# A change to a kernel

A Trainium2 kernel in Tile for eight cores. Each change is traced through the code before it is run; then its result is given, and at the end why.

## The inputs

From the reference program:

~~~python
D_MODEL = 1024
BATCH = 1
SEQ = 512
DEPTH = 1
D_PLE = 256
M_HEADS = 4
M_QK = 128
M_V = 256
M_WIDTH = M_HEADS * M_V
M_CHUNK = 64
CONV_W = 4
A_HEADS = 8
A_DH = 64
A_WIDTH = A_HEADS * A_DH
IDX_HEADS = 8
IDX_DH = 64
TOPK_MAX = 256
Q_BLOCK = 128
REL_BUCKETS = 32
REL_MAX_DIST = 128
D_MIX = M_WIDTH + A_WIDTH
EPS = 1e-6
PROJ_SIZES = [
    M_HEADS * M_QK,
    M_HEADS * M_QK,
    M_WIDTH,
    M_WIDTH,
    M_WIDTH,
    2 * M_HEADS,
    A_WIDTH,
    A_WIDTH,
    A_WIDTH,
    A_WIDTH,
    IDX_HEADS * IDX_DH,
    IDX_DH,
    IDX_HEADS,
]
PROJ_TOTAL = int(sum(PROJ_SIZES))
SPLIT_POINTS = [int(v) for v in np.cumsum(PROJ_SIZES)[:-1]]
kernel_name = "hybrid_mlstm_dsa_parallel_heads"
_drawn_inputs = setup_float32
def setup_float32(seed: int = 0) -> dict:
    key = jax.random.key(0)
    ks = jax.random.split(key, 16)
    f32 = jnp.float32
    x = jax.random.normal(ks[0], (BATCH, SEQ, D_MODEL), f32)
    p = jax.random.normal(ks[1], (DEPTH, BATCH, SEQ, D_PLE), f32)
    w_in = jax.random.normal(ks[2], (DEPTH, D_MODEL, PROJ_TOTAL), f32) * D_MODEL ** -0.5
    i_bias = 0.1 * jax.random.normal(ks[3], (DEPTH, M_HEADS), f32)
    f_bias = jnp.linspace(3.0, 6.0, M_HEADS, dtype=f32)[None] + 0.1 * jax.random.normal(ks[4], (DEPTH, M_HEADS), f32)
    b_gate = jnp.concatenate([i_bias, f_bias], axis=-1)
    conv_w = jax.random.normal(ks[5], (DEPTH, CONV_W, 2 * M_HEADS * M_QK), f32) * CONV_W ** -0.5
    w_out = jax.random.normal(ks[6], (DEPTH, D_MIX, D_MODEL), f32) * D_MIX ** -0.5
    norm_in = 1.0 + 0.1 * jax.random.normal(ks[7], (DEPTH, D_MODEL), f32)
    m_norm = 1.0 + 0.1 * jax.random.normal(ks[8], (DEPTH, M_WIDTH), f32)
    rel_bias = 0.5 * jax.random.normal(ks[9], (REL_BUCKETS, A_HEADS), f32)
    w_ple = jax.random.normal(ks[10], (DEPTH, D_PLE, D_MODEL), f32) * D_PLE ** -0.5
    w_ple_gate = jax.random.normal(ks[11], (DEPTH, D_MODEL, D_MODEL), f32) * D_MODEL ** -0.5
    norm_final = 1.0 + 0.1 * jax.random.normal(ks[12], (D_MODEL,), f32)
    return {"x": x, "p": p, "w_in": w_in, "b_gate": b_gate, "conv_w": conv_w, "w_out": w_out,
            "norm_in": norm_in, "m_norm": m_norm, "rel_bias": rel_bias, "w_ple": w_ple,
            "w_ple_gate": w_ple_gate, "norm_final": norm_final}
def setup_float32(seed=0):
    import zlib
    import numpy as np
    out = dict(_drawn_inputs(seed))
    spreads = {}
    factors = {}
    for name, (base, spread) in spreads.items():
        noise = np.random.default_rng([zlib.crc32(name.encode()), seed]).standard_normal(out[name].shape)
        drawn = base * np.exp(spread * noise) if base else spread * noise
        out[name] = __import__('jax').numpy.asarray(drawn.astype(out[name].dtype))
    for name, factor in factors.items():
        out[name] = (out[name] * factor).astype(out[name].dtype)
    return out
def setup_inputs():
    return {k: jnp.asarray(v).astype(jnp.bfloat16) for k, v in setup_float32(0).items()}
~~~

## The kernel

This version passes the check below.

~~~python
import math
import numpy as np
from concourse import mybir
import concourse.bass as bass
from concourse.libnrt import PhysicalAddress, logical_to_physical_core_id
from concourse.replica_groups import get_cc_xor_peer_info
f32 = mybir.dt.float32
bf = mybir.dt.bfloat16
ALU = mybir.AluOpType
AF = mybir.ActivationFunctionType
AX = mybir.AxisListType
ET = mybir.EngineType
CORES = ("core_a", "core_b", "hbm")
EPS = 1e-6
BIG = 1e30
GRP = [list(range(8))]
def input_shard_spec():
    return {"p": (None, None, CORES, None), "x": (None, CORES, None), "m_norm": (None, CORES)}
def _bf16(a):
    import ml_dtypes
    return np.ascontiguousarray(a.astype(ml_dtypes.bfloat16))
def _constants():
    p = np.arange(128)
    rowsel = np.zeros((12, 4, 128))
    for i in range(4):
        for part in range(3):
            rowsel[part * 4 + i, i, :] = 1.0
    dist = np.maximum(511 - np.arange(1024), 0)
    lg = np.log(np.maximum(dist, 1).astype(np.float32) / np.float32(16))
    large = 16 + (lg / np.float32(math.log(8.0)) * np.float32(16)).astype(np.int32)
    bucket = np.where(dist < 16, dist, np.minimum(large, 31))
    onehot = (np.arange(32)[:, None] == bucket[None, 320:576]).astype(np.float64)
    onehot[31, :] -= 1.0
    half = p // 64
    t = p % 64
    mask = np.zeros((8, 128, 256))
    for c in range(8):
        s = half[:, None] * 256 + np.arange(256)[None, :]
        mask[c] = np.where(s <= (c * 64 + t)[:, None], 0.0, -BIG)
    return _bf16(onehot), _bf16(mask), _bf16(rowsel.reshape(12, 512))
def kernel(tc, ins, outs):
    nc = tc.nc
    V, S, G, T = nc.vector, nc.scalar, nc.gpsimd, nc.tensor
    oh_np, mask_np, rs_np = _constants()
    oh_d = nc.inline_tensor(oh_np, name="k_oh")
    mask_d = nc.inline_tensor(mask_np, name="k_mask")
    rs_d = nc.inline_tensor(rs_np, name="k_rs")
    win = ins["w_in"][0]
    x_d = ins["x"][0]
    with tc.sbuf_pool(name="sb", bufs=1) as sb, \
            tc.sbuf_pool(name="wk", bufs=2) as wk, \
            tc.psum_pool(name="ps", bufs=4) as ps, \
            tc.tile_pool(name="dr", bufs=1, space=bass.MemoryType.DRAM) as drp:
        def mm_tile(shape, dt=f32, name="mm"):
            return ps.tile(shape, dt, name=name, tag="mm", bufs=3)
        def ms_tile(shape, dt=f32, name="ms"):
            return ps.tile(shape, dt, name=name, tag="ms", bufs=1)
        def lg_tile(shape, dt=f32, name="lg"):
            return ps.tile(shape, dt, name=name, tag="lg", bufs=4)
        def st(shape, name, dt=bf):
            return sb.tile(shape, dt, name=name)
        def dma(out, in_):
            return nc.sync.dma_start(out=out, in_=in_)
        def wload(tile_ap, off, n, k0=0, k1=8):
            return dma(tile_ap, win[128 * k0:128 * k1, bass.ds(off, n)].rearrange("(k p) n -> p k n", p=128))
        ikr = st([128, 8, 64], "ikr")
        uT = st([128, 8, 512], "uT")
        uTv = uT[:].rearrange("p k (r t) -> p k r t", r=8)
        qr = st([128, 8, 64], "qr")
        kr = st([128, 9, 512], "kr")
        vr = st([128, 8, 4, 64], "vr")
        azr = st([128, 8, 64], "azr")
        hr = st([128, 8, 2, 64], "hr")
        mxr = st([1, 8, 64], "mxr")
        qkx = st([128, 2, 512], "qkx")
        evs = [st([128, 8, 256], "ev%d" % f) for f in range(2)]
        wrm = st([128, 512], "wrm")
        V.memset(wrm[:], 0.0)
        V.memset(qr[:], 0.0)
        V.memset(evs[0][:], 0.0)
        ones_b = st([128, 128], "ones_b")
        G.memset(ones_b[:], 1.0)
        ident_t = st([128, 128], "ident")
        G.affine_select(out=ident_t[:], in_=ones_b[:], pattern=[[-1, 128]], compare_op=ALU.is_equal, fill=0.0, base=0, channel_multiplier=1)
        G.memset(evs[1][:], 0.0)
        ident = ident_t[:]
        def after(inst, dep):
            tc.add_manual_dep(inst.ins, dep.ins.name, mybir.DependencyInfo(mybir.DependencyClass.Sync, mybir.DependencyReason.DATA), reason="queue order")
        with tc.manual_schedule(engines={ET.PE, ET.Activation, ET.DVE, ET.Pool, ET.SP}), \
                tc.collective(replica_groups=GRP, shared_outs=[ikr[:], uT[:], qr[:], kr[:], vr[:], azr[:], hr[:], mxr[:], qkx[:]] + [e[:] for e in evs], sems=12) as cc:
            s_ik, s_u, s_q, s_k, s_v, s_z, s_h, s_m, s_x, s_l, *s_os = cc.sems
            local = nc.gpsimd.remote_dma_broadcast_local_sem_inc
            def bc(*a, **k):
                return cc.remote_dma_broadcast_einops(*a, local_sem=s_l, **k)
            def token():
                return G.memset(tokt[:], 0.0)
            x2 = st([128, 512], "x2")
            dma(x2[:], x_d.rearrange("t (d f) -> d t f", d=2))
            gn8 = st([8, 128], "gn8")
            dma(gn8[:], ins["norm_in"][0].rearrange("(k p) -> k p", p=128))
            wik = st([128, 8, 72], "wik")
            dma(wik[:], win[:, 6664:6736].rearrange("(k p) n -> p k n", p=128))
            wiq = st([128, 8, 512], "wiq")
            for q in range(4):
                dma(wiq[:, 2 * q:2 * q + 2, :], win[256 * q:256 * q + 256, 6152:6664].rearrange("(k p) n -> p k n", p=128))
            pid = nc.sync.partition_id()
            head = pid // 2
            gpid = nc.gpsimd.partition_id()
            ghead = gpid // 2
            maskc = st([128, 256], "maskc")
            dma(maskc[:], mask_d[bass.ds(pid, 1), :, :].rearrange("a p f -> (a p) f"))
            oh = st([32, 256], "oh")
            dma(oh[:], oh_d[:, :])
            rb = st([32, 8], "rb")
            dma(rb[:], ins["rel_bias"][:, :])
            w2 = st([128, 8, 128], "w2")
            wload(w2[:, 0:4, 0:64], pid * 64 + 4104, 64, 0, 4)
            wload(w2[:, 0:4, 64:128], pid * 64 + 4616, 64, 0, 4)
            S.preload_act_table_set("natural_log_exp_and_others")
            tokt = st([128, 1], "tokt", f32)
            ceps1 = st([128, 1], "ceps1", f32)
            G.memset(ceps1[:], EPS)
            iqbd = st([128, 4, 2, 64], "iqbd")
            G.memset(iqbd[:], 0.0)
            pair_t = st([128, 2, 64], "pair_b")
            G.affine_select(out=pair_t[:], in_=ones_b[:].rearrange("p (a b) -> p a b", a=2), pattern=[[0, 2], [-1, 64]], compare_op=ALU.is_equal, fill=0.0, base=0, channel_multiplier=1)
            G.affine_select(out=pair_t[:], in_=pair_t[:], pattern=[[0, 2], [-1, 64]], compare_op=ALU.not_equal, fill=1.0, base=-64, channel_multiplier=1)
            delta = pair_t[:, 0, :]
            Lx = st([128, 129], "Lx", f32)
            G.memset(Lx[:, 0:1], 3e38)
            mrg = st([128, 130], "mrg", f32)
            G.memset(mrg[:, 129:130], -0.1 * BIG)
            def warm(n):
                wp = mm_tile([128, 512], name="wp")
                for _ in range(n):
                    T.matmul(wp[:], lhsT=wrm[:, 0:128], rhs=wrm[:], start=True, stop=True)
            warm(5)
            tp = mm_tile([128, 4, 2, 64], bf, name="tp")
            for c in range(4):
                T.transpose(tp[:, c, :, :].rearrange("p a b -> p (a b)"), x2[:, 128 * c:128 * c + 128], ident)
            sqT = st([128, 4, 2, 64], "sqT")
            S.activation(out=sqT[:], in_=tp[:], func=AF.Square)
            gcp = ms_tile([128, 8], bf, name="gcp")
            T.transpose(gcp[:], gn8[:], ident[0:8, 0:8])
            gcol = st([128, 8], "gcol", f32)
            V.tensor_copy(gcol[:], gcp[:])
            xg = st([128, 8, 64], "xg")
            V.tensor_tensor(out=xg[:].rearrange("p (d c) t -> p c d t", d=2), in0=tp[:], in1=gcol[:].rearrange("p (d c) -> p c d", d=2).unsqueeze(3).broadcast_to([128, 4, 2, 64]), op=ALU.mult)
            ssp = ms_tile([128, 64], name="ssp")
            warm(1)
            for n_ in range(8):
                T.matmul(ssp[:], lhsT=ones_b[:], rhs=sqT[:, n_ // 2, n_ % 2, :], start=n_ == 0, stop=n_ == 7)
            rstd = st([128, 64], "rstd", f32)
            S.activation(out=rstd[:], in_=ssp[:], func=AF.Ln, scale=1.0 / 1024, bias=ceps1[:])
            S.activation(out=rstd[:], in_=rstd[:], func=AF.Exp, scale=-0.5)
            warm(4)
            uTo = st([128, 8, 64], "uTo")
            for hf in range(2):
                V.tensor_tensor(out=uTo[:, 4 * hf:4 * hf + 4, :], in0=xg[:, 4 * hf:4 * hf + 4, :], in1=rstd[:].unsqueeze(1).broadcast_to([128, 4, 64]), op=ALU.mult)
            ikp = mm_tile([128, 64], name="ikp")
            for k in range(8):
                for d in range(2):
                    T.matmul(ikp[64 * d:64 * d + 64, :], lhsT=wik[:, k, 0:64], rhs=uTo[:, k, :], start=k == 0, stop=k == 7)
            iko = st([128, 64], "iko")
            S.activation(out=iko[:], in_=ikp[:], func=AF.Copy)
            n_ik = bc(ikr[:], iko[:], remote_sem=s_ik, repeat="R p f -> S p R f")
            n_u = bc(uTv, uTo[:], remote_sem=s_u, repeat="R p k f -> S p k R f")
            tok_u = token()
            cc.wait_inc(s_ik, n_ik, acquire=[ikr[:]])
            cc.wait_inc(s_u, n_u, acquire=[uT[:]])
            iwp = ms_tile([128, 4], name="iwp")
            for k in range(8):
                for d in range(2):
                    T.matmul(iwp[64 * d:64 * d + 64, :], lhsT=uTo[:, k, :], rhs=wik[:, k, 64 + d::2], start=k == 0, stop=k == 7)
            iqp = mm_tile([128, 4, 64], name="iqp")
            for k in range(8):
                for j in range(4):
                    T.matmul(iqp[:, j, :], lhsT=wiq[:, k, 128 * j:128 * j + 128], rhs=uTo[:, k, :], start=k == 0 and j == 0, stop=k == 7, skip_group_check=True)
            iws = st([128, 4], "iws", f32)
            V.tensor_scalar(out=iws[:], in0=iwp[:], scalar1=float(64 ** -0.5 * 8 ** -0.5), scalar2=None, op0=ALU.mult)
            wsel = st([128, 4, 64], "wsel")
            V.tensor_tensor(out=wsel[:], in0=delta.unsqueeze(1).broadcast_to([128, 4, 64]), in1=iws[:].unsqueeze(2).broadcast_to([128, 4, 64]), op=ALU.mult)
            S.activation(out=iqbd[0:64, :, 0, :], in_=iqp[0:64], func=AF.Copy)
            V.tensor_copy(iqbd[64:128, :, 1, :], iqp[64:128])
            after(wload(w2[:, 4:8, 0:64], pid * 64 + 4104, 64, 4, 8), tok_u)
            wload(w2[:, 4:8, 64:128], pid * 64 + 4616, 64, 4, 8)
            wv = st([128, 8, 200], "wv")
            dma(wv[:, :, 192:200], win[:, 4096:4104].rearrange("(k p) n -> p k n", p=128))
            for k0 in (0, 4):
                wload(wv[:, k0:k0 + 4, 0:128], pid * 128 + 1024, 128, k0, k0 + 4)
                wload(wv[:, k0:k0 + 4, 128:192], pid * 64 + 5128, 64, k0, k0 + 4)
            bg = st([128, 8], "bg")
            dma(bg[:], ins["b_gate"][0:1, :].to_broadcast([128, 8]))
            wz = st([128, 8, 128], "wz")
            wload(wz[:], pid * 128 + 3072, 128)
            small = st([5, 128], "small")
            dma(small[0:4, :], ins["conv_w"][0][:, bass.ds(head * 128 + (pid % 2) * 512, 128)])
            dma(small[4:5, :], ins["m_norm"][:, :])
            rsl = st([12, 4, 128], "rsl")
            dma(rsl[:].rearrange("p a b -> p (a b)"), rs_d[:, :])
            wqk = st([128, 8, 128], "wqk")
            wload(wqk[:], head * 128 + (pid % 2) * 512, 128)
            w3 = st([128, 8, 64], "w3")
            wo_ = st([128, 8, 128], "wo_")
            bdr = drp.tile([8, 256], bf, name="bdr")
            bias = st([128, 4, 640], "bias")
            b0 = bdr[:]
            po = st([64, 256], "po")
            wple = st([128, 2, 1024], "wple")
            wout = st([128, 12, 1024], "wout")
            wg = st([128, 8, 1024], "wg")
            gfin = st([128, 512], "gfin")
            sel_t = st([128, 2, 2, 64], "sel")
            G.affine_select(out=sel_t[:], in_=ones_b[:].unsqueeze(1).broadcast_to([128, 2, 128]).rearrange("p j (a b) -> p j a b", a=2), pattern=[[-64, 2], [0, 2], [-1, 64]], compare_op=ALU.is_equal, fill=0.0, base=0, channel_multiplier=1)
            sel = sel_t[:].rearrange("p j a b -> p j (a b)")
            ones_f = st([128, 128], "ones_f", f32)
            G.memset(ones_f[:], 1.0)
            tri_t = st([128, 128], "tri", f32)
            G.affine_select(out=tri_t[:], in_=ones_f[:], pattern=[[1, 128]], compare_op=ALU.is_ge, fill=0.0, base=0, channel_multiplier=-1)
            zer = st([128, 512], "zer", f32)
            G.memset(zer[:], 0.0)
            swap_t = st([128, 128], "swap", f32)
            G.affine_select(out=swap_t[:], in_=zer[:, 0:128], pattern=[[-1, 128]], compare_op=ALU.not_equal, fill=1.0, base=64, channel_multiplier=1)
            G.affine_select(out=swap_t[:], in_=swap_t[:], pattern=[[-1, 128]], compare_op=ALU.not_equal, fill=1.0, base=-64, channel_multiplier=1)
            flip_t = st([128, 128], "flip")
            G.affine_select(out=flip_t[:], in_=zer[:, 0:128], pattern=[[1, 128]], compare_op=ALU.not_equal, fill=1.0, base=-63, channel_multiplier=1)
            G.affine_select(out=flip_t[:], in_=flip_t[:], pattern=[[1, 128]], compare_op=ALU.not_equal, fill=1.0, base=-191, channel_multiplier=1)
            flip, tri, swap = flip_t[:], tri_t[:], swap_t[:]
            pair = st([128, 128], "pair", f32)
            G.tensor_copy(pair[:], pair_t[:].rearrange("p a b -> p (a b)"))
            mhalf = st([128, 1], "mhalf", f32)
            G.memset(mhalf[:], -0.5)
            pad = st([128, 515], "pad")
            G.memset(pad[:, 0:3], 0.0)
            qkscale = st([128, 1], "qkscale", f32)
            G.memset(qkscale[0:64], 0.125)
            G.memset(qkscale[64:128], 1.0)
            c1e18 = st([128, 1], "c1e18", f32)
            G.memset(c1e18[:], 1e-18)
            ceps = st([128, 1], "ceps", f32)
            G.memset(ceps[:], float(math.log(EPS)))
            k256 = st([1, 128], "k256")
            G.memset(k256[:], 256.0)
            G.memset(bias[:], 0.0)
            rel = st([128, 4, 512], "rel")
            for j in range(4):
                qk = lg_tile([128, 512], name="qk")
                T.matmul(qk[:], lhsT=iqbd[:, j, :, :], rhs=ikr[:], start=True, stop=True)
                if j % 2 == 0:
                    S.activation(out=rel[:, j, :], in_=qk[:], func=AF.Relu)
                else:
                    V.tensor_scalar(out=rel[:, j, :], in0=qk[:], scalar1=0.0, scalar2=None, op0=ALU.max)
            scp = mm_tile([128, 256], name="scp")
            for j in range(4):
                for hf in range(2):
                    T.matmul(scp[64 * hf:64 * hf + 64, :], lhsT=wsel[:, j, :], rhs=rel[:, j, 256 * hf:256 * hf + 256], start=j == 0, stop=j == 3)
            sc0 = st([128, 256], "sc0", f32)
            V.tensor_tensor(out=sc0[:], in0=scp[:], in1=maskc[:], op=ALU.add)
            scw = st([128, 256], "scw", f32)
            marks = []
            def topk(r0, r1):
                for r in range(r0, r1):
                    src = sc0 if r == 0 else scw
                    marks.append(V.max(out=Lx[:, 1 + 8 * r:9 + 8 * r], in_=src[:]))
                    if r < 15:
                        V.match_replace(out=scw[:], in_to_replace=Lx[:, 1 + 8 * r:9 + 8 * r], in_values=src[:], imm_value=-3e38)
            topk(0, 14)
            bsb = st([8, 256], "bsb")
            bp = mm_tile([8, 256], name="bp")
            T.matmul(bp[:], lhsT=rb[:], rhs=oh[:], start=True, stop=True)
            S.activation(out=bsb[:], in_=bp[:], func=AF.Copy)
            def proj(w, name, m=128):
                pt = mm_tile([m, 512], name=name)
                for k in range(8):
                    T.matmul(pt[:], lhsT=w[:, k, :], rhs=uT[:, k, :], start=k == 0, stop=k == 7)
                return pt
            def wpart(t, name, a, b):
                return dma(t[:, a:b, :], ins[name][0][128 * a:128 * b, :].rearrange("(k p) n -> p k n", p=128))
            p2 = proj(w2, "p2")
            qkT = st([128, 512], "qkT")
            S.activation(out=qkT[:], in_=p2[:], func=AF.Copy, scale=qkscale[:])
            qs = qkT[0:64, :].rearrange("p (s f) -> p s f", s=8)
            for arm in tc.SwitchCoreId([ET.Pool], n=128):
                par = arm.logical & 1
                hs = slice(64 * par, 64 * par + 64)
                n_q = bc(qr[hs], qs, remote_sem=s_q, rearrange="R p S f -> S p R f")
                n_k = bc(kr[hs, 1 - par:9 - par, :], qkT[64:128, :], remote_sem=s_k, repeat="R p f -> S p R f")
            tok_k = token()
            after(dma(bdr[:], bsb[:]), tok_k)
            wload(w3[:], pid * 64 + 5640, 64)
            wload(wo_[:], pid * 128 + 2048, 128)
            cc.wait_inc(s_q, n_q, acquire=[qr[:]])
            cc.wait_inc(s_k, n_k, acquire=[kr[:]])
            vm = st([128, 4, 192], "vm")
            gi = st([128, 4, 2], "gi", f32)
            g8 = st([128, 4, 8], "g8", f32)
            pvs = [lg_tile([128, 200], name="pv") for _ in range(4)]
            for k in range(8):
                for i in range(4):
                    T.matmul(pvs[i][:], lhsT=uT[:, k, 128 * i:128 * i + 128], rhs=wv[:, k, :], start=k == 0, stop=k == 7)
            for i in range(4):
                S.activation(out=g8[:, i, :], in_=pvs[i][:, 192:200], func=AF.Copy)
            colp = ms_tile([128, 16], bf, name="colp")
            T.transpose(colp[:, 0:5], small[:, :], ident[0:5, 0:5])
            cols = st([128, 5], "cols", f32)
            S.activation(out=cols[:], in_=colp[:, 0:5], func=AF.Copy)
            G.tensor_tensor(out=gi[:].unsqueeze(3), in0=g8[:].rearrange("p i (a h) -> p i a h", a=2)[:, :, :, bass.ds(ghead, 1)],
                            in1=bg[:].rearrange("p (a h) -> p a h", a=2)[:, :, bass.ds(ghead, 1)].unsqueeze(1).broadcast_to([128, 4, 2, 1]), op=ALU.add)
            S.activation(out=vm[:, 0, :], in_=pvs[0][:, 0:192], func=AF.Copy)
            fabs = st([128, 4], "fabs", f32)
            S.activation(out=fabs[:], in_=gi[:, :, 1], func=AF.Abs)
            S.activation(out=vm[:, 1, :], in_=pvs[1][:, 0:192], func=AF.Copy)
            S.activation(out=fabs[:], in_=fabs[:], func=AF.Exp, scale=-1.0)
            lf = st([128, 4], "lf", f32)
            S.activation(out=lf[:], in_=gi[:, :, 1], func=AF.Relu, scale=-1.0)
            S.activation(out=fabs[:], in_=fabs[:], func=AF.Ln, bias=1.0)
            S.preload_act_table_set("silu_and_others")
            G.tensor_tensor(out=lf[:], in0=lf[:], in1=fabs[:], op=ALU.add)
            pl = st([128, 3], "pl", f32)
            G.tensor_copy(pl[:, 0:1], lf[:, 0:1])
            for q in (1, 2):
                G.tensor_tensor(out=pl[:, q:q + 1], in0=pl[:, q - 1:q], in1=lf[:, q:q + 1], op=ALU.add)
            pz = proj(wz, "pz")
            bp_ = ms_tile([128, 4], name="bcum")
            T.matmul(bp_[:], lhsT=tri, rhs=lf[:], start=True, stop=False, skip_group_check=True)
            T.matmul(bp_[:, 1:4], lhsT=ones_f[:], rhs=pl[:], start=False, stop=True, skip_group_check=True)
            ab = st([128, 2, 4], "ab", f32)
            ab_i = S.activation(out=ab[:, 1, :], in_=bp_[:], func=AF.Copy, scale=-1.0)
            for i in (2, 3):
                vm_i = S.activation(out=vm[:, i, :], in_=pvs[i][:, 0:192], func=AF.Copy)
            for d in range(2):
                i_ = dma(bias[64 * d:64 * d + 64, :, bass.ds(pid * 64, 192)], bass.AP(tensor=b0.tensor, offset=b0.offset + 256 * d, ap=[[1, 64], [512, 4], [1, 192]]))
                if d == 0:
                    after(i_, ab_i)
            dma(po[:], ins["p"][0, 0])
            wpart(wout, "w_out", 8, 10)
            sz = st([128, 512], "sz")
            S.activation(out=sz[:], in_=pz[:], func=AF.Silu)
            G.tensor_tensor(out=ab[:, 0, :], in0=gi[:, :, 0], in1=ab[:, 1, :], op=ALU.subtract)
            abv = ab[:, 0, :]
            parts = st([128, 3, 4], "parts")
            res = st([128, 2, 4], "res", f32)
            G.tensor_copy(parts[:, 0, :], abv)
            G.tensor_tensor(out=res[:, 0, :], in0=abv, in1=parts[:, 0, :], op=ALU.subtract)
            G.tensor_copy(parts[:, 1, :], res[:, 0, :])
            G.tensor_tensor(out=res[:, 1, :], in0=res[:, 0, :], in1=parts[:, 1, :], op=ALU.subtract)
            G.tensor_copy(parts[:, 2, :], res[:, 1, :])
            n_v = bc(vr[:], vm[:, :, 128:192], remote_sem=s_v, repeat="R p a f -> S p R a f")
            cc.wait_inc(s_v, n_v, acquire=[vr[:]])
            lnc = st([128, 4], "lnc", f32)
            G.tensor_scalar(out=lnc[:], in0=ab[:, 0, :], scalar1=float(math.log(128 ** -0.5)), scalar2=None, op0=ALU.add)
            diag = st([128, 4, 128], "diag")
            G.tensor_tensor(out=diag[:], in0=ident.unsqueeze(1).broadcast_to([128, 4, 128]),
                            in1=cols[:, 0:4].unsqueeze(2).broadcast_to([128, 4, 128]), op=ALU.mult)
            mn4 = st([128, 1], "mn4", f32)
            G.tensor_scalar(out=mn4[:], in0=cols[:, 4:5], scalar1=0.5, scalar2=None, op0=ALU.mult)
            szm = st([128, 512], "szm")
            G.tensor_scalar(out=szm[:], in0=sz[:], scalar1=mn4[:], scalar2=None, op0=ALU.mult)
            pq = proj(wqk, "pmq")
            S.activation(out=pad[:, 3:515], in_=pq[:], func=AF.Copy)
            trp = ms_tile([12, 128], bf, name="trp")
            T.transpose(trp[:], parts[:].rearrange("p a b -> p (a b)"), ident)
            trs = st([12, 128], "trs")
            S.activation(out=trs[:], in_=trp[:], func=AF.Copy)
            p3 = mm_tile([128, 256], name="p3")
            for k in range(8):
                for d in range(2):
                    T.matmul(p3[64 * d:64 * d + 64, :], lhsT=w3[:, k, :], rhs=uT[:, k, 256 * d:256 * d + 256], start=k == 0, stop=k == 7)
            pc = mm_tile([128, 512], name="pc")
            for j in range(4):
                T.matmul(pc[:], lhsT=diag[:, j, :], rhs=pad[:, j:j + 512], start=j == 0, stop=j == 3)
            rw = mm_tile([128, 4, 128], name="rw")
            for i in range(4):
                T.matmul(rw[:, i, :], lhsT=rsl[:, i, :], rhs=trs[:], start=True, stop=True)
            azT = st([64, 512], "azT")
            for d in range(2):
                S.activation(out=azT[:, 256 * d:256 * d + 256], in_=p3[64 * d:64 * d + 64, :], func=AF.Copy)
            qko = st([128, 512], "qko")
            qko_i = S.activation(out=qko[:], in_=pc[:], func=AF.Silu)
            S.preload_act_table_set("exp_and_others")
            azs = azT[:].rearrange("p (s f) -> p s f", s=8)
            for arm in tc.SwitchCoreId([ET.Pool], n=128):
                par = arm.logical & 1
                peer = get_cc_xor_peer_info(arm.logical, 1, node_id_4=arm.node_id_4)
                cc.remote_dma(qkx[:, par, :], qko[:], remote_sem=s_x, pid=peer.peer_pid, routing_id=peer.peer_routing_id, dma_engine_mask=peer.peer_dma_mask, local_sem=s_l)
                n_z = bc(azr[64 * par:64 * par + 64], azs, remote_sem=s_z, rearrange="R p S f -> S p R f")
                G.tensor_copy(qkx[:, par, :], qko[:])
            tok_x = token()
            after(wpart(wout, "w_out", 10, 12), qko_i)
            for a in (0, 2):
                wpart(wout, "w_out", a, a + 2)
            for dh in range(2):
                dma(gfin[64 * dh:64 * dh + 64, :], ins["norm_final"][512 * dh:512 * dh + 512].unsqueeze(0).to_broadcast([64, 512]))
            wpart(wple, "w_ple", 0, 1)
            cc.wait_inc(s_x, 16, acquire=[qkx[:]])
            cc.wait_inc(s_z, n_z, acquire=[azr[:]])
            M = st([128, 512], "M", f32)
            V.tensor_tensor_scan(out=M[:], data0=rw[:].rearrange("p a b -> p (a b)"), data1=zer[:], initial=0.0, op0=ALU.max, op1=ALU.max)
            topk(14, 16)
            E = st([128, 4, 512], "E")
            for i in range(4):
                S.activation(out=E[:, i, 128 * i:512], in_=M[:, 128 * i:512], func=AF.Exp, scale=-1.0, bias=lnc[:, i:i + 1])
                dsl = E[:, i, 128 * i:128 * i + 128]
                G.affine_select(out=dsl, in_=dsl, pattern=[[1, 128]], compare_op=ALU.is_ge, fill=0.0, base=0, channel_multiplier=-1)
            qm, km = qkx[:, 0, :], qkx[:, 1, :]
            poo = mm_tile([128, 512], name="poo")
            def poomm(k0, k1):
                for k in range(k0, k1):
                    T.matmul(poo[:], lhsT=wo_[:, k, :], rhs=uT[:, k, :], start=k == 0, stop=k == 7)
            poomm(0, 4)
            ms = ms_tile([128, 512], name="misc")
            lsw, mc, dcol, rsb = ms[:, 0:129], ms[:, 136:140], ms[:, 144:148], ms[:, 160:416].rearrange("p (j t) -> p j t", j=4)
            poomm(4, 6)
            for c in range(4):
                T.matmul(mc[:, c:c + 1], lhsT=M[0:1, 128 * c:128 * c + 128], rhs=ones_f[0:1, 0:1], start=True, stop=True, skip_group_check=True)
            T.matmul(lsw, lhsT=swap, rhs=Lx[:], start=True, stop=True, skip_group_check=True)
            poomm(6, 8)
            thr = st([128, 1], "thr", f32)
            V.tensor_tensor(out=mrg[:, 0:129], in0=lsw[:, 128::-1], in1=Lx[:], op=ALU.min)
            V.reduce_max(out=thr[:], in_=mrg[:], axis=AX.X)
            msk = st([128, 256], "msk")
            V.tensor_scalar(out=msk[:], in0=sc0[:], scalar1=thr[:], scalar2=-BIG, op0=ALU.is_lt, op1=ALU.mult)
            lgs = []
            def lgmm(j):
                lg = lg_tile([128, 512], name="lg")
                T.matmul(lg[:], lhsT=qr[:, 2 * j:2 * j + 2, :], rhs=kr[:, 2 * j + 1, :], start=True, stop=False, skip_group_check=True)
                T.matmul(lg[:], lhsT=flip, rhs=bias[:, j, 128:640], start=False, stop=False, skip_group_check=True)
                lgs.append(lg)
            def mkmm(j):
                for d in range(2):
                    T.matmul(lgs[j][:, 256 * d:256 * d + 256], lhsT=sel[:, d, :], rhs=msk[:], start=False, stop=True, skip_group_check=True)
            PT = st([128, 4, 512], "PT")
            def stmm(i, dst):
                T.matmul(dst, lhsT=km[:, 128 * i:128 * i + 128], rhs=qm[:, 128 * i:512], start=True, stop=True, skip_group_check=True)
            def ptmul(i, src):
                V.tensor_tensor(out=PT[:, i, 128 * i:512], in0=src, in1=E[:, i, 128 * i:512], op=ALU.mult)
            st0 = mm_tile([128, 512], name="st0")
            stmm(0, st0[:])
            ptmul(0, st0[:])
            st1 = mm_tile([128, 384], name="st1")
            stmm(1, st1[:])
            ptmul(1, st1[:])
            to = st([128, 512], "to")
            S.activation(out=to[:], in_=poo[:], func=AF.Tanh, scale=0.5)
            azp = st([128, 4, 64], "azp")
            for d in range(2):
                sl = slice(64 * d, 64 * d + 64)
                S.activation(out=azp[sl], in_=azr[sl, d::2, :], func=AF.Tanh, scale=0.5)
            S.preload_act_table_set("natural_log_exp_and_others")
            gt = st([128, 512], "gt")
            for f in range(2):
                fs = slice(256 * f, 256 * f + 256)
                G.tensor_scalar(out=gt[:, fs], in0=to[:, fs], scalar1=1.0, scalar2=None, op0=ALU.add)
                G.tensor_tensor(out=gt[:, fs], in0=gt[:, fs], in1=szm[:, fs], op=ALU.mult)
            st2 = mm_tile([128, 384], name="st2")
            stmm(2, st2[:, 0:256])
            stmm(3, st2[:, 256:384])
            ptmul(2, st2[:, 0:256])
            ptmul(3, st2[:, 256:384])
            lgmm(0)
            mkmm(0)
            lgmm(1)
            mkmm(1)
            nmc = st([128, 4], "nmc", f32)
            V.tensor_tensor(out=nmc[:], in0=mc, in1=ab[:, 1, :], op=ALU.add)
            emc = st([128, 4], "emc", f32)
            S.activation(out=emc[:], in_=nmc[:], func=AF.Exp, scale=-2.0, bias=ceps[:])
            feat = st([128, 12, 64], "feat")
            Ps = []
            hold = {}
            sm4 = st([128, 4], "sm4", f32)
            def rmax(j):
                nmx = wk.tile([128, 1], f32, name="nmx", bufs=4)
                V.reduce_max(out=nmx[:], in_=lgs[j][:], axis=AX.X, negate=True)
                P = wk.tile([128, 512], bf, name="P", bufs=4)
                S.activation(out=P[:], in_=lgs[j][:], func=AF.Exp, bias=nmx[:], accum_out=sm4[:, j:j + 1])
                Ps.append(P)
            def transp(j):
                pt_ = mm_tile([128, 4, 128], bf, name="ptp2")
                for c in range(4):
                    T.transpose(pt_[:, c, :], Ps[j][:, 128 * c:128 * c + 128], ident)
                hold[j] = pt_
            def evac(j, eng):
                pts = wk.tile([128, 4, 128], bf, name="pts", bufs=4)
                if eng is S:
                    S.activation(out=pts[:], in_=hold[j][:], func=AF.Copy)
                else:
                    V.tensor_copy(pts[:], hold[j][:])
                hold[j] = pts
            def av(j):
                for d in range(2):
                    h = 2 * j + d
                    for c in range(4):
                        T.matmul(haT[64 * d:64 * d + 64, j, :], lhsT=vr[:, h, c, :], rhs=hold[j][:, c, 64 * d:64 * d + 64], start=c == 0, stop=c == 3)
            hg = st([128, 8, 2, 64], "hg")
            nums = []
            def nummm(f):
                num = mm_tile([128, 256], name="num")
                lo, hi = 256 * f, 256 * f + 256
                for i in range(2 * f + 2):
                    a = max(lo, 128 * i)
                    T.matmul(num[:, a - lo:256], lhsT=vm[:, i, 0:128], rhs=PT[:, i, a:hi], start=i == 0, stop=i == 2 * f + 1, skip_group_check=True)
                nums.append(num)
            def amul(f):
                return V.tensor_tensor(out=hg[:, 4 * f:4 * f + 4, 0, :], in0=nums[f][:].rearrange("p (s f) -> p s f", s=4), in1=gt[:, 256 * f:256 * f + 256].rearrange("p (s f) -> p s f", s=4), op=ALU.mult)
            def nsq(f):
                S.activation(out=hg[:, 4 * f:4 * f + 4, 1, :], in_=nums[f][:].rearrange("p (s f) -> p s f", s=4), func=AF.Square)
            nummm(0)
            nsq(0)
            nummm(1)
            nsq(1)
            for c in range(4):
                for i in range(c + 1):
                    T.matmul(dcol[:, c:c + 1], lhsT=PT[:, i, 128 * c:128 * c + 128], rhs=ones_b[:, 0:1], start=i == 0, stop=i == c, skip_group_check=True)
            dnc = st([128, 4], "dnc", f32)
            S.activation(out=dnc[:], in_=dcol, func=AF.Square, scale=float(EPS ** 0.5))
            rmax(0)
            amul(0)
            amul_last = amul(1)
            mxc = st([128, 4], "mxc")
            V.scalar_tensor_tensor(out=mxc[:], in0=emc[:], scalar=float(EPS * math.exp(56.0)), in1=dnc[:], op0=ALU.min, op1=ALU.max)
            lgmm(2)
            mkmm(2)
            mxp = mm_tile([1, 4, 128], bf, name="mxp")
            for c in range(4):
                T.transpose(mxp[:, c, :], mxc[:, c:c + 1], ident)
            mxs = st([1, 512], "mxs")
            lgmm(3)
            mkmm(3)
            V.tensor_copy(mxs[:], mxp[:].rearrange("p a b -> p (a b)"))
            n_h = bc(hr[:].rearrange("p r a f -> p r (a f)"), hg[:].rearrange("p s a f -> p s (a f)"), remote_sem=s_h, rearrange="R p S f -> S p R f")
            n_m = bc(mxr[:], mxs[:].rearrange("p (s f) -> p s f", s=8), remote_sem=s_m, rearrange="R p S f -> S p R f")
            G.tensor_scalar(out=azp[:], in0=azp[:], scalar1=1.0, scalar2=0.5, op0=ALU.add, op1=ALU.mult)
            for d in range(2):
                sl = slice(64 * d, 64 * d + 64)
                G.tensor_tensor(out=azp[sl], in0=azp[sl], in1=azr[sl, d::2, :], op=ALU.mult)
            after(wpart(wout, "w_out", 4, 6), amul_last)
            wpart(wout, "w_out", 6, 8)
            wpart(wple, "w_ple", 1, 2)
            for k in (0, 4, 2, 6):
                wpart(wg, "w_ple_gate", k, k + 2)
            cc.wait_inc(s_h, n_h, acquire=[hr[:]])
            cc.wait_inc(s_m, n_m, acquire=[mxr[:]])
            rmax(1)
            transp(0)
            rmax(2)
            evac(0, V)
            transp(1)
            rmax(3)
            evac(1, V)
            rcp = st([128, 4], "rcp", f32)
            V.reciprocal(out=rcp[:], in_=sm4[:])
            haT = lg_tile([128, 4, 64], name="haT")
            av(0)
            transp(2)
            av(1)
            transp(3)
            evac(2, V)
            for j in range(4):
                for d in range(2):
                    sl = slice(64 * d, 64 * d + 64)
                    T.matmul(rsb[sl, j, :], lhsT=rcp[sl, j:j + 1].broadcast_to([64, 64]), rhs=pair[sl, 0:64], start=True, stop=True, skip_group_check=True)
            evac(3, S)
            av(2)
            azq = st([128, 4, 64], "azq", f32)
            V.tensor_tensor(out=azq[:], in0=rsb, in1=azp[:], op=ALU.mult)
            av(3)
            ssm = lg_tile([128, 4, 64], name="ssm")
            for h in range(4):
                for e in range(2):
                    T.matmul(ssm[:, h, :], lhsT=ones_b[:], rhs=hr[:, 2 * h + e, 1, :], start=e == 0, stop=False, skip_group_check=True)
                T.matmul(ssm[:, h, :], lhsT=k256[:], rhs=mxr[0:1, 2 * h, :], start=False, stop=True, skip_group_check=True)
            rsm = st([128, 4, 64], "rsm", f32)
            S.activation(out=rsm[:], in_=ssm[:], func=AF.Ln, scale=1.0 / 256, bias=c1e18[:])
            S.activation(out=rsm[:], in_=rsm[:], func=AF.Exp, scale=-0.5)
            S.preload_act_table_set("exp_and_others")
            V.tensor_tensor(out=feat[:, 8:12, :], in0=haT[:], in1=azq[:], op=ALU.mult)
            for hh in range(2):
                V.tensor_tensor(out=feat[:, 4 * hh:4 * hh + 4, :].rearrange("p (h e) t -> p h e t", e=2), in0=hr[:, 4 * hh:4 * hh + 4, 0, :].rearrange("p (h e) t -> p h e t", e=2),
                                in1=rsm[:, 2 * hh:2 * hh + 2, :].unsqueeze(2).broadcast_to([128, 2, 2, 64]), op=ALU.mult)
            pT = st([128, 2, 64], "pT")
            ptp = mm_tile([128, 2, 64], bf, name="ptp")
            for k in range(2):
                T.transpose(ptp[:, k, :], po[:, 128 * k:128 * k + 128], ident[0:64, 0:64])
            S.activation(out=pT[:], in_=ptp[:], func=AF.Copy)
            plp = mm_tile([128, 512], name="plp")
            for k in range(2):
                for dh in range(2):
                    T.matmul(plp[64 * dh:64 * dh + 64, :], lhsT=pT[:, k, :], rhs=wple[:, k, 512 * dh:512 * dh + 512], start=k == 0, stop=k == 1)
            hNs = [lg_tile([128, 256], name="hN") for _ in range(2)]
            def hnmm(f, ks, last=False):
                for k in ks:
                    for dh in range(2):
                        T.matmul(hNs[f][64 * dh:64 * dh + 64, :], lhsT=feat[:, k, :], rhs=wout[:, k, 512 * dh + 256 * f:512 * dh + 256 * f + 256], start=False, stop=last and k == ks[-1], skip_group_check=True)
            for f in range(2):
                T.matmul(hNs[f][:], lhsT=ident, rhs=x2[:, 256 * f:256 * f + 256], start=True, stop=False, skip_group_check=True)
            for f in range(2):
                hnmm(f, (8, 9, 10, 11))
            hnmm(0, tuple(range(8)), True)
            hb = st([128, 512], "hb")
            hTp = mm_tile([128, 4, 2, 64], bf, name="hTp")
            hT = st([128, 8, 64], "hT")
            hTv = hT[:].rearrange("p (d c) t -> p c d t", d=2)
            hnmm(1, tuple(range(5)))
            for f in range(2):
                S.activation(out=hb[:, 256 * f:256 * f + 256], in_=hNs[f][:], func=AF.Copy)
                for c in (2 * f, 2 * f + 1):
                    T.transpose(hTp[:, c, :, :].rearrange("p a b -> p (a b)"), hb[:, 128 * c:128 * c + 128], ident)
                V.tensor_copy(hTv[:, 2 * f:2 * f + 2], hTp[:, 2 * f:2 * f + 2])
                if f == 0:
                    hnmm(1, (5, 6, 7), True)
            pleh = st([128, 512], "pleh")
            S.activation(out=pleh[:], in_=plp[:], func=AF.Copy, scale=0.5)
            xp = st([128, 512], "xp", f32)
            for f in range(2):
                V.tensor_tensor(out=xp[:, 256 * f:256 * f + 256], in0=hNs[f][:], in1=pleh[:, 256 * f:256 * f + 256], op=ALU.add)
            gNs = [mm_tile([128, 256], name="gN") for _ in range(2)]
            for k in (0, 1, 4, 5, 2, 3, 6, 7):
                for f in range(2):
                    for dh in range(2):
                        T.matmul(gNs[f][64 * dh:64 * dh + 64, :], lhsT=hT[:, k, :], rhs=wg[:, k, 512 * dh + 256 * f:512 * dh + 256 * f + 256], start=k == 0, stop=k == 7)
            cc.wait_inc(s_l, 8 * local + 16, acquire_for_writing=[iko[:], uTo[:], qkT[:], vm[:], azT[:], qko[:], hg[:], mxs[:]], block_collective=True)
            hp = st([128, 512], "hp", f32)
            th = st([128, 512], "th")
            s2 = st([128, 2], "s2", f32)
            junk = st([128, 512], "junk")
            for f in range(2):
                fs = slice(256 * f, 256 * f + 256)
                S.activation(out=th[:, fs], in_=gNs[f][:], func=AF.Tanh, scale=0.5)
            for f in range(2):
                fs = slice(256 * f, 256 * f + 256)
                V.tensor_tensor(out=th[:, fs], in0=th[:, fs], in1=pleh[:, fs], op=ALU.mult)
                V.tensor_tensor(out=hp[:, fs], in0=th[:, fs], in1=xp[:, fs], op=ALU.add)
                S.activation(out=junk[:, fs], in_=hp[:, fs], func=AF.Square, scale=1.0 / 32, accum_out=s2[:, f:f + 1])
            s2p = ms_tile([128, 1], name="s2p")
            for f in range(2):
                T.matmul(s2p[:], lhsT=pair[:], rhs=s2[:, f:f + 1], start=f == 0, stop=f == 1)
            r2 = st([128, 1], "r2", f32)
            V.tensor_scalar(out=r2[:], in0=s2p[:], scalar1=EPS, scalar2=None, op0=ALU.add)
            G.tensor_tensor(out=r2[:], in0=r2[:], in1=mhalf[:], op=ALU.pow)
            on = st([128, 512], "on")
            for f in range(2):
                fs = slice(256 * f, 256 * f + 256)
                V.scalar_tensor_tensor(out=on[:, fs], in0=hp[:, fs], scalar=r2[:], in1=gfin[:, fs], op0=ALU.mult, op1=ALU.mult)
            for arm in tc.SwitchCoreId([ET.Pool]):
                rank = arm.logical % 8
                if rank == 0:
                    for f in range(2):
                        cc.wait_inc(s_os[f], 80, acquire=[evs[f][:]])
                else:
                    peer = get_cc_xor_peer_info(arm.logical, rank, node_id_4=arm.node_id_4)
                    for f in range(2):
                        cc.remote_dma(evs[f][:, rank, :], on[:, 256 * f:256 * f + 256], remote_sem=s_os[f], pid=peer.peer_pid, routing_id=peer.peer_routing_id, dma_engine_mask=peer.peer_dma_mask)
            ov = outs[0][0].rearrange("(r t) d -> t r d", t=64)
            S.dma_start(out=outs[0][0][0:64, :].rearrange("t (d f) -> d t f", d=2), in_=on[:])
            for f in range(2):
                for dh in range(2):
                    (nc.sync, S)[dh].dma_start(out=ov[:, 1:8, 512 * dh + 256 * f:512 * dh + 256 * f + 256], in_=evs[f][64 * dh:64 * dh + 64, 1:8, :])
~~~

## The check

Each version is built for the chip and then run in the instruction-level simulator with its race detector on. The run must end, and the outputs must be finite and agree with the reference within bounds. A version can fail by a data race, a semaphore race, a deadlock, NaN or inf, wrong values, a read of memory that it has not written, or a refusal by the build. The simulator fills memory that was never written with NaN and refuses most reads of bytes that still belong to an earlier tile. Tile gives a tile its slot at its first write; tiles of one tag take their slots in the order in which the code first writes them, while other ready work may be reordered; a deadlock over slots is found when the kernel is built.

## Change 1, to the kernel above

~~~diff
--- before.py
+++ after.py
@@ -189,6 +189,8 @@
             for k0 in (0, 4):
                 wload(wv[:, k0:k0 + 4, 0:128], pid * 128 + 1024, 128, k0, k0 + 4)
                 wload(wv[:, k0:k0 + 4, 128:192], pid * 64 + 5128, 64, k0, k0 + 4)
+            po = st([64, 256], "po")
+            dma(po[:], ins["p"][0, 0])
             bg = st([128, 8], "bg")
             dma(bg[:], ins["b_gate"][0:1, :].to_broadcast([128, 8]))
             wz = st([128, 8, 128], "wz")
@@ -205,7 +207,6 @@
             bdr = drp.tile([8, 256], bf, name="bdr")
             bias = st([128, 4, 640], "bias")
             b0 = bdr[:]
-            po = st([64, 256], "po")
             wple = st([128, 2, 1024], "wple")
             wout = st([128, 12, 1024], "wout")
             wg = st([128, 8, 1024], "wg")
@@ -321,6 +322,10 @@
             for q in (1, 2):
                 G.tensor_tensor(out=pl[:, q:q + 1], in0=pl[:, q - 1:q], in1=lf[:, q:q + 1], op=ALU.add)
             pz = proj(wz, "pz")
+            pT = st([128, 2, 64], "pT")
+            ptp = mm_tile([128, 2, 64], bf, name="ptp")
+            for k in range(2):
+                T.transpose(ptp[:, k, :], po[:, 128 * k:128 * k + 128], ident[0:64, 0:64])
             bp_ = ms_tile([128, 4], name="bcum")
             T.matmul(bp_[:], lhsT=tri, rhs=lf[:], start=True, stop=False, skip_group_check=True)
             T.matmul(bp_[:, 1:4], lhsT=ones_f[:], rhs=pl[:], start=False, stop=True, skip_group_check=True)
@@ -332,8 +337,8 @@
                 i_ = dma(bias[64 * d:64 * d + 64, :, bass.ds(pid * 64, 192)], bass.AP(tensor=b0.tensor, offset=b0.offset + 256 * d, ap=[[1, 64], [512, 4], [1, 192]]))
                 if d == 0:
                     after(i_, ab_i)
-            dma(po[:], ins["p"][0, 0])
             wpart(wout, "w_out", 8, 10)
+            S.activation(out=pT[:], in_=ptp[:], func=AF.Copy)
             sz = st([128, 512], "sz")
             S.activation(out=sz[:], in_=pz[:], func=AF.Silu)
             G.tensor_tensor(out=ab[:, 0, :], in0=gi[:, :, 0], in1=ab[:, 1, :], op=ALU.subtract)
@@ -391,7 +396,7 @@
                 wpart(wout, "w_out", a, a + 2)
             for dh in range(2):
                 dma(gfin[64 * dh:64 * dh + 64, :], ins["norm_final"][512 * dh:512 * dh + 512].unsqueeze(0).to_broadcast([64, 512]))
-            wpart(wple, "w_ple", 0, 1)
+            wpart(wple, "w_ple", 0, 2)
             cc.wait_inc(s_x, 16, acquire=[qkx[:]])
             cc.wait_inc(s_z, n_z, acquire=[azr[:]])
             M = st([128, 512], "M", f32)
@@ -515,6 +520,7 @@
             dnc = st([128, 4], "dnc", f32)
             S.activation(out=dnc[:], in_=dcol, func=AF.Square, scale=float(EPS ** 0.5))
             rmax(0)
+            rmax(1)
             amul(0)
             amul_last = amul(1)
             mxc = st([128, 4], "mxc")
@@ -527,6 +533,7 @@
             mxs = st([1, 512], "mxs")
             lgmm(3)
             mkmm(3)
+            rmax(2)
             V.tensor_copy(mxs[:], mxp[:].rearrange("p a b -> p (a b)"))
             n_h = bc(hr[:].rearrange("p r a f -> p r (a f)"), hg[:].rearrange("p s a f -> p s (a f)"), remote_sem=s_h, rearrange="R p S f -> S p R f")
             n_m = bc(mxr[:], mxs[:].rearrange("p (s f) -> p s f", s=8), remote_sem=s_m, rearrange="R p S f -> S p R f")
@@ -536,40 +543,36 @@
                 G.tensor_tensor(out=azp[sl], in0=azp[sl], in1=azr[sl, d::2, :], op=ALU.mult)
             after(wpart(wout, "w_out", 4, 6), amul_last)
             wpart(wout, "w_out", 6, 8)
-            wpart(wple, "w_ple", 1, 2)
             for k in (0, 4, 2, 6):
                 wpart(wg, "w_ple_gate", k, k + 2)
             cc.wait_inc(s_h, n_h, acquire=[hr[:]])
             cc.wait_inc(s_m, n_m, acquire=[mxr[:]])
-            rmax(1)
+            haT = lg_tile([128, 4, 64], name="haT")
+            rmax(3)
             transp(0)
-            rmax(2)
             evac(0, V)
             transp(1)
-            rmax(3)
             evac(1, V)
+            av(0)
+            transp(2)
+            evac(2, V)
+            av(1)
+            ssm = lg_tile([128, 4, 64], name="ssm")
             rcp = st([128, 4], "rcp", f32)
             V.reciprocal(out=rcp[:], in_=sm4[:])
-            haT = lg_tile([128, 4, 64], name="haT")
-            av(0)
-            transp(2)
-            av(1)
             transp(3)
-            evac(2, V)
+            evac(3, V)
             for j in range(4):
                 for d in range(2):
                     sl = slice(64 * d, 64 * d + 64)
                     T.matmul(rsb[sl, j, :], lhsT=rcp[sl, j:j + 1].broadcast_to([64, 64]), rhs=pair[sl, 0:64], start=True, stop=True, skip_group_check=True)
-            evac(3, S)
             av(2)
             azq = st([128, 4, 64], "azq", f32)
             V.tensor_tensor(out=azq[:], in0=rsb, in1=azp[:], op=ALU.mult)
+            for e in range(2):
+                T.matmul(ssm[:], lhsT=ones_b[:], rhs=hr[:, e::2, 1, :], start=e == 0, stop=False, skip_group_check=True)
+            T.matmul(ssm[:], lhsT=k256[:], rhs=mxr[0:1, 0::2, :], start=False, stop=True, skip_group_check=True)
             av(3)
-            ssm = lg_tile([128, 4, 64], name="ssm")
-            for h in range(4):
-                for e in range(2):
-                    T.matmul(ssm[:, h, :], lhsT=ones_b[:], rhs=hr[:, 2 * h + e, 1, :], start=e == 0, stop=False, skip_group_check=True)
-                T.matmul(ssm[:, h, :], lhsT=k256[:], rhs=mxr[0:1, 2 * h, :], start=False, stop=True, skip_group_check=True)
             rsm = st([128, 4, 64], "rsm", f32)
             S.activation(out=rsm[:], in_=ssm[:], func=AF.Ln, scale=1.0 / 256, bias=c1e18[:])
             S.activation(out=rsm[:], in_=rsm[:], func=AF.Exp, scale=-0.5)
@@ -578,11 +581,6 @@
             for hh in range(2):
                 V.tensor_tensor(out=feat[:, 4 * hh:4 * hh + 4, :].rearrange("p (h e) t -> p h e t", e=2), in0=hr[:, 4 * hh:4 * hh + 4, 0, :].rearrange("p (h e) t -> p h e t", e=2),
                                 in1=rsm[:, 2 * hh:2 * hh + 2, :].unsqueeze(2).broadcast_to([128, 2, 2, 64]), op=ALU.mult)
-            pT = st([128, 2, 64], "pT")
-            ptp = mm_tile([128, 2, 64], bf, name="ptp")
-            for k in range(2):
-                T.transpose(ptp[:, k, :], po[:, 128 * k:128 * k + 128], ident[0:64, 0:64])
-            S.activation(out=pT[:], in_=ptp[:], func=AF.Copy)
             plp = mm_tile([128, 512], name="plp")
             for k in range(2):
                 for dh in range(2):
~~~

### Trace

1. Hunks in order.
 - `po` is allocated and loaded after the `wv` loads; the old allocation is dropped.
 - `pT`/`ptp` transposes move between `pz` and `bcum` (tag "mm", 3 slots).
 - The old `po` DMA goes; the `pT` copy sits on ScalarE before `sz`.
 - `wple` loads as 0:2 in one DMA; the 1:2 load goes.
 - `rmax(1)`, `rmax(2)` move before the s_h wait.
 - The attention tail is reordered: `haT`/`ssm` tile() calls move, `evac(3)` moves to VectorE, `ssm` goes from 12 to 3 matmuls before `av(3)`.
 - The late `pT` block goes.

2. Is `po` written before its new reader? `dma(po[:], ins["p"][0, 0])` stands on SP after the `wv` loads, well before `T.transpose(ptp[:, k, :], po[...], ident[0:64, 0:64])`. Nothing ahead of it on SP waits on PE beyond early work; the named edge there is `tok_u`, from Pool. Tile orders the DMA write before the read. Shapes: [64,128] in, [128,64] bf16 out, twice, into one bf16 tile. Legal, and 64 elements is an even unit-step run, so the pairwise transpose write the Trainium skill describes for PSUM lands each element at its own address.

3. Does the extra "mm" tile close a slot cycle? First writes run scp, bp, p2, pz, ptp, pmq, p3, pc, rw, poo. pz takes scp's slot (read by `sc0`), and ptp takes bp's (read by `bsb`, long issued). pmq takes p2's (read by `qkT`). p3 takes ptp's, read by `pT`; ScalarE reaches `pT` then `sz` before `pad`, and both inputs precede pmq on PE. pc takes pz's slot, read by `sz`. rw needs pmq's, read by `pad`; poo needs p3's, read by `azT`, which does not wait on poo. No cycle there.

4. Tail of "mm": num0, num1, mxp, four ptp2, plp, hTp, gN, gN. ptp2_0 needs num0 (`nsq(0)`, `amul(0)`), ptp2_1 num1, ptp2_2 mxp (`mxs`), ptp2_3 ptp2_0 (`evac(0, V)`). plp needs `evac(1)`, hTp `evac(2)`, first gN `evac(3)`, second gN plp, read by `pleh`. ScalarE issues `pleh` after `hb`, which needs only hN, so PE is not waited on circularly.

5. Early `rmax`: does each index exist and hold data? `rmax(1)` follows `lgmm(1)`/`mkmm(1)`; `rmax(2)` follows `mkmm(2)`. On VectorE the order is rmax0, rmax1, amul0, amul1, mxc, rmax2, mxs. PE needs `mxc` for the mxp transposes, but `mxc` is ahead of rmax2 on VectorE, so rmax2 cannot block mxc. `Ps` is appended 0,1,2,3; nmx and P have 4 buffers each. `sm4` columns 0 to 3 are all filled before `V.reciprocal`, which follows `rmax(3)`.

6. "lg" slots: lgs0..3 fill four. haT's first write is `av(0)`, taking lgs0 after Exp 0; ssm's first write comes next, taking lgs1 after Exp 1. hN takes lgs2 and lgs3, freed by Exp 2 and 3. tile() order agrees with write order.

7. PE/VectorE handshake: transp0, transp1, av0, transp2, av1, transp3, rsb, av2, ssm, av3 against evac0, evac1, evac2, rcp, evac3, azq. evac2 needs transp2, after av0, which needs evac0. evac3 needs transp3, after av1, which needs evac1. rsb needs rcp, already ahead of evac3. Each wait points backward. `hold[j]` is the SBUF copy at every `av(j)`.

8. Is wide `ssm` equal? Old rhs was `hr[:, 2 * h + e, 1, :]`; `hr[:, e::2, 1, :]` gives rows e, e+2, e+4, e+6, so h=0,1,3 match. `mxr[0:1, 0::2, :]` gives 2h. N = 256 fp32, 1 KiB, one bank. The first matmul clears the bank and covers all columns; two more add. `hr` and `mxr` are acquired by the waits above. haT groups live in another bank, so interleaving is harmless.

9. `wple` in one DMA: rows 0:256 to [128,2,1024], both halves written before `plp`. `pT` is a Copy, and the Trainium skill says cheap functions like copy sit in every table set, so the silu set serves it. Broadcasts still number eight, so `8 * local + 16` stands.

10. Weighing: no fault was met. The riskiest new access is the early `ptp` in a three-slot tag; `S.activation(out=pT[:], in_=ptp[:], ...)` before `sz` closes it. The version is expected to pass.

Verdict before the run: it passes the check (chance of passing: 90 in 100).

### Result

The version passed the check.

## Why change 1 passed

A near version deadlocked:

~~~text
concourse.bass_interp.DeadlockException: Deadlock detected!
Tile bcum_763 (needed by I-764, InstMatmult from kernel.py::330) is waiting for a slot of tag 'ms' of pool 'ps' (bufs=1); all of that tag's slots are held by ptp_751.
If the tiles on a line above must be live at the same time, raise bufs= for their tag or give some of them another tag.
Core 0, ins I-765, InstMatmult from kernel.py::331 deadlocked waiting for instruction I-764, InstMatmult from kernel.py::330 to start in instruction I-765
Core 0, ins I-767, InstActivation from kernel.py::333 deadlocked waiting for instruction I-765, InstMatmult from kernel.py::331 to complete in instruction I-767
[cut]
~~~

From that version to this one:

~~~diff
--- before.py
+++ after.py
@@ -322,9 +322,9 @@
             for q in (1, 2):
                 G.tensor_tensor(out=pl[:, q:q + 1], in0=pl[:, q - 1:q], in1=lf[:, q:q + 1], op=ALU.add)
+            pz = proj(wz, "pz")
             pT = st([128, 2, 64], "pT")
-            ptp = ms_tile([128, 2, 64], bf, name="ptp")
+            ptp = mm_tile([128, 2, 64], bf, name="ptp")
             for k in range(2):
                 T.transpose(ptp[:, k, :], po[:, 128 * k:128 * k + 128], ident[0:64, 0:64])
-            pz = proj(wz, "pz")
             bp_ = ms_tile([128, 4], name="bcum")
             T.matmul(bp_[:], lhsT=tri, rhs=lf[:], start=True, stop=False, skip_group_check=True)
~~~

The tightest place is `ptp` beside `bcum`. The printed order on ScalarE is `ab_i = S.activation(out=ab[:, 1, :], in_=bp_[:], ...)`, the two `vm` copies, then `S.activation(out=pT[:], in_=ptp[:], ...)`. So `ptp`'s only reader is queued behind a reader of `bcum`.

The near version had `ptp = ms_tile(...)`. Tag "ms" has `bufs=1`. Its first `bcum` matmul, I-764, needed the slot `ptp_751` held. The second, I-765, waited for I-764, and the activation I-767, by its line number (333, two below the second matmul) the `ab` copy, waited for I-765. The `pT` copy that frees `ptp` stands behind that copy on ScalarE; that last edge is read from the code, as the message is cut. The cycle is closed.

Here `ptp = mm_tile([128, 2, 64], bf, name="ptp")` takes a "mm" slot, so `bcum` needs only `colp`'s slot, freed by the earlier `cols` copy. `ab_i` then completes and `pT` runs. In "mm", `ptp` reuses `bp`'s slot and passes it on to `p3`, and nothing that the `pT` copy waits for waits on `p3`.

The deciding rule comes from the message and the code: where `tc.manual_schedule` keeps the engine's order as written, a one-slot tile whose reader is queued behind a reader of the next tile of that tag deadlocks. Moving `pz` ahead of the transposes was not run alone; the tag by itself removes the printed cycle.

On a chip. No chip run of this version is shown, and a pass in the simulator leaves that open.

The trace in hindsight. Step 3 decided it: the "mm" sequence scp, bp, p2, pz, ptp, pmq, p3, pc, rw, poo recounts correctly, and p3 inherits ptp's slot. It did not say that `ab_i` precedes the `pT` copy on ScalarE, nor check that `bcum` takes its "ms" slot from `colp`. That neighbour, where the near version died, went unexamined; step 10 names only `sz` as the closing neighbour.

No conclusion proved false here, but step 8 lists "h=0,1,3" and leaves out h=2, whose row e+4 matches as well. Broadcasts recount to eight and the `ssm` matmuls fall from 12 to 3. The pass settles the open doubts on slot cycles in "mm" and "lg" under the builder's check. No step rested on left-out lines.

To carry over. When a PSUM tile with a delayed evacuation is inserted ahead of another tile, check its tag's slot count and whether the evacuation is queued, on its engine, behind a reader of the next tile of that tag.
